# A change to a kernel

A Trainium2 kernel in raw Bass. Each change is traced through the code before it is run; then its result is given, and at the end why.

## The inputs

From the reference program:

~~~python
D_MODEL = 2048
BATCH = 1
SEQ = 256
DEPTH = 2
N_A_LAYERS = DEPTH // 2
N_B_LAYERS = DEPTH - N_A_LAYERS
SSM_WIDTH = D_MODEL // 2
SSM_GROUP = 16
SSM_GROUPS = SSM_WIDTH // SSM_GROUP
SSM_STATE = 64
DT_MIN = 0.001
DT_MAX = 0.1
N_HEADS = 16
HEAD_DIM = 128
N_KV_HEADS = 4
HEADS_PER_KV = N_HEADS // N_KV_HEADS
ATTN_WIDTH = N_HEADS * HEAD_DIM
KV_WIDTH = N_KV_HEADS * HEAD_DIM
N_BRANCH = 3
CMP_BLOCK = 32
CMP_STRIDE = 16
SEL_BLOCK = 64
N_SELECT = 16
WINDOW = 512
Q_BLOCK = 64
B_IN_WIDTH = ATTN_WIDTH * (1 + N_BRANCH) + N_BRANCH * N_HEADS
LN_EPS = 1e-5
DEEPNORM_ALPHA = (2 * DEPTH) ** 0.25
DEEPNORM_BETA = (8 * DEPTH) ** -0.25
MASK_VALUE = -1e30
FORCE_SCORE = 1e6
DEPTH_2 = 1
EPS = 1e-6
CHUNK = 64
A_HEADS = 8
A_DK = 128
A_DV = 128
A_WIDTH = A_HEADS * A_DV
B_QK_HEADS = 4
B_V_HEADS = 8
B_DK = 128
B_DV = 128
B_WIDTH = B_V_HEADS * B_DV
CONV = 4
B_CONV_CH = 2 * B_QK_HEADS * B_DK + B_WIDTH
MIX_WIDTH = A_WIDTH + B_WIDTH
P_HEADS = 8
N_KEYS = 128
P_DKEY = 256
def setup_inputs(seed=0):
    out = dict(first_inputs(seed))
    for name, value in second_inputs(seed + 1).items():
        if name != "x":
            out[name + "_2"] = value
    return out
def setup_inputs(seed=0):
    import zlib
    import numpy as np
    out = dict(_drawn_inputs(seed))
    spreads = {}
    factors = {'a_lam_re': 64.0,
     'a_lam_im': 29.016,
     'a_log_dt': 31.488,
     'a_b_re': 34.808,
     'a_b_im': 36.864,
     'a_c_re': 34.184,
     'a_c_im': 34.304,
     'a_b_glu': 61.037,
     'cmp_pos_k': 64.0,
     'cmp_pos_v': 8.0,
     'hgrn_norm_g_2': 57.886,
     'gdn_norm_g_2': 58.392,
     'final_norm_g_2': 24.596,
     'ffn_norm_g_2': 19.873}
    for name, (base, spread) in spreads.items():
        noise = np.random.default_rng([zlib.crc32(name.encode()), seed]).standard_normal(out[name].shape)
        drawn = base * np.exp(spread * noise) if base else spread * noise
        out[name] = jnp.asarray(drawn.astype(out[name].dtype))
    for name, factor in factors.items():
        out[name] = (out[name] * factor).astype(out[name].dtype)
    return out
~~~

## The kernel

This version passes the check below. Parts that the changes do not touch are left out, as marked.

~~~python
import itertools
from collections import namedtuple
from contextlib import ExitStack
import numpy as np
import concourse.bass as bass
from concourse import mybir
F32 = mybir.dt.float32
F32R = mybir.dt.float32r
BF16 = mybir.dt.bfloat16
U32 = mybir.dt.uint32
ALU = mybir.AluOpType
ACT = mybir.ActivationFunctionType
AX = mybir.AxisListType
P = 128
T = 256
# ... lines 16 to 22 left out
BANKS = 3
BANK = 512
# ... lines 25 to 29 left out
NCMP, CSTRIDE, CBLOCK = (T - 32) // 16 + 1, 16, 32
# ... lines 31 to 33 left out
ALPHA = 4.0 ** 0.25
# ... lines 35 to 46 left out
AT_B_OUT = AT_B_IN + N_B_IN
# ... lines 48 to 82 left out
Stage = namedtuple("Stage", "sync tensor scalar vector gpsimd last_rows last_squares", defaults=(None,) * 3)
# ... lines 84 to 86 left out
    before = c - SLOTS
# ... lines 88 to 93 left out
    def __call__(self, ins, sem=None):
        sem = self.own if sem is None else sem
# ... lines 96 to 99 left out
class Kernel:
    def __init__(self, nc, ctx, ins, out):
        self.nc, self.ctx, self.ins, self.out, self.part = nc, ctx, ins, out, []
# ... lines 103 to 109 left out
        self.bank_free = self.sem("bank_free")
        self.cleared = self.sem("semaphores_cleared")
        (self.rows_done, self.rows_drained, self.first_in, self.normed, self.turned, self.flattened, self.x_high,
         self.x_low, self.x_packed) = (self.sem("next_" + n) for n in
                                       "rows_done rows_drained first_pieces normed turned flattened x_high x_low "
                                       "x_packed".split())
        self.kept = []
        self.issued = 0
        self.vstep, self.astep, self.gstep = self.sem("vector_step"), self.sem("scalar_step"), self.sem("pool_step")
# ... lines 119 to 122 left out
        self.part = []
    def sem(self, name):
        handle = self.nc.alloc_semaphore(name)
        self.part.append(handle)
        return handle
    def owned(self):
        own, self.part = self.part, []
# ... lines 130 to 139 left out
    def at(self, off, n):
        assert WORK0 + off + n <= MEM, (off, n)
        return self.mem[:, WORK0 + off:WORK0 + off + n]
    def split_x(self, low, at=0, n=KC * T):
        return self.rounded[:, X_HIGH + at:X_HIGH + at + n], self.at(low, n // 2).bitcast(BF16)
    def split_small(self, low, n, at=0):
# ... lines 146 to 151 left out
    def stepper(self, eng, own):
        key = id(own)
        if key not in self.steps:
            self.steps[key] = Steps(eng, own)
        self.steps[key].eng = eng
        return self.steps[key]
    def stream(self, sp, upto, ahead=RAW):
        upto = min(PIECES * upto + ahead, PIECES * AT_EXPERTS + RAW)
        while self.issued < upto:
# ... lines 161 to 164 left out
            src = self.ins[name]
            groups = (end - i) // RAW
            if i >= RAW and groups >= 2 and not PIECES * AT_GLU <= i < PIECES * AT_A_OUT:
                with sp.Fori(0, groups) as g:
                    for j in range(RAW):
                        sp.wait_ge(self.low_done, g * RAW + (i + j - RAW + 1))
                        sp.dma_start(self.raw(ring(i + j) % RAW),
                                     src[bass.ds(g * RAW + (i + j + shift), 1)].rearrange("a p n -> (a p) n")
                                     ).then_inc(self.landed[ring(i + j) % RAW], 16)
                self.issued += groups * RAW
            else:
                if i >= RAW:
                    sp.wait_ge(self.low_done, i - RAW + 1)
                sp.dma_start(self.raw(ring(i) % RAW), src[source(i) + shift]).then_inc(self.landed[ring(i) % RAW], 16)
# ... lines 179 to 217 left out
        t, part = divmod(c, PIECES)
# ... lines 219 to 242 left out
    def split_and_drain(self, eng, first, n, split, emit=None):
        def pieces(c, g):
            for part in range(PIECES):
                split(eng, PIECES * (first + c) + part, g, PIECES * BANKS)
# ... lines 247 to 283 left out
class FirstTile:
# ... lines 285 to 291 left out
        for part in range(PIECES):
# ... lines 293 to 295 left out
    def turn(self, pe, src, tt, h):
        k = self.k
        pe.wait_ge(k.normed, 4 * self.index + 2 * tt + h + 1)
        for q in (2 * h, 2 * h + 1):
            if tt:
                pe.wait_ge(k.flattened, 8 * self.index + q + 1)
            for i in range(4):
                at = tt * D + (4 * q + i) * P
                mm = k.nc.tensor.transpose(k.ps[:, self.banks[q], i * P:(i + 1) * P], src[:, at:at + P], k.ident)
            mm.then_inc(k.turned, 1)
# ... lines 306 to 320 left out
    def flatten(self, act, tt, q):
        k = self.k
        act.wait_ge(k.turned, 8 * self.index + 4 * tt + q + 1)
# ... lines 324 to 343 left out
class Residual:
# ... lines 345 to 351 left out
        at = PIECES * (self.first + j)
        return range(at + (0 if j else RAW), at + PIECES)
    def drained(self, j):
        return self.first + j + 1 + BANKS
    def fetch(self, sp, upto):
        for i, (to, name, layer) in enumerate(self.loads):
            self.k.stream(sp, self.first + 2 + 2 * i, ahead=0)
            src = self.k.ins[name]
            sp.dma_start(to, src if layer is None else src[layer]).then_inc(self.rows_in, 16)
# ... lines 361 to 368 left out
        for part in range(2):
# ... lines 370 to 400 left out
    def last_rows(self, dve, v, tt):
        k, n = self.k, self.n
        t = self.first + n - 1
        at = tt * D + (n - 2) * 256
# ... lines 405 to 416 left out
        at = tt * D + (n - 1) * 256
# ... lines 418 to 427 left out
        else:
            out.then_inc(k.bank_free, 1)
            dve.wait_ge(k.bank_free, self.drained(n - 1))
# ... lines 431 to 434 left out
        at = tt * D + j * 256
        a(self.k.nc.scalar.activation(self.stats[:, 64:320], self.dst[:, at:at + 256], ACT.Square,
                                      accum_out=self.stats[:, self.n * tt + j:self.n * tt + j + 1]), self.squared)
    def last_squares(self, act, a, tt):
# ... lines 439 to 443 left out
        else:
            act.wait_ge(k.bank_free, self.drained(self.n - 1))
# ... lines 446 to 454 left out
    def high(self, act):
        k, n = self.k, self.n
        a = k.stepper(act, k.astep)
        def squares(j):
            act.wait_ge(k.bank_free, self.drained(j))
# ... lines 460 to 467 left out
    def low(self, dve):
        k, n = self.k, self.n
        v = k.stepper(dve, k.vstep)
        def rows(a, j):
            return a.rearrange("p (a n) -> p a n", a=TT)[:, :, j * 256:(j + 1) * 256]
        for j in range(n):
            for c in self.pieces(j):
                k.low(dve, c)
            if 0 < j < n - 1:
# ... lines 477 to 482 left out
                if self.scale != 1.0:
                    dve.wait_ge(k.bank_free, self.drained(j - 1))
# ... lines 485 to 490 left out
STEP = 4
# ... lines 492 to 500 left out
def s5_mixer(k):
# ... lines 502 to 505 left out
    names = "lr li ldt dt lrdt x r half mag sh am1 inv t0 t1 m2 m4 dec p0 p1 p2 p3 zero".split()
# ... lines 507 to 513 left out
    for block, of in ((cs1, "c s ns"), (power[0], "cr ci nci"), (power[1], "ar ai nai")):
        for i, name in enumerate(of.split()):
# ... lines 516 to 534 left out
    xs, z_done, g_high, g_low, sig_done, y_done, y_high, y_low = (k.sem(n) for n in (
        "x_rows z_silu g_high g_low sigmoids y_gated y_high y_low").split())
# ... lines 537 to 541 left out
    loaded, consts, bc_in, skip_in = (k.sem(n) for n in "s5_params consts_landed s5_matrices s5_channels".split())
    dt_ready, angle, trig, negated, cleared, b_in_dense, c_in_dense, dense_ready, expanded, based, coefs = (
        k.sem(n) for n in ("dt_ready angle_ready trig_ready c_negated cleared b_dense c_dense dense_ready expanded "
                           "bases coefficients").split())
# ... lines 546 to 551 left out
    powers, turned, b_copied, c_powers = (k.sem(n) for n in "b_powers b_turned b_copied c_powers".split())
    gel = k.at(S5_GEL, 2048)
    NEAR = STEP - 1
# ... lines 555 to 558 left out
    s_sum, s_read, m_sum, decay, decay_wide, m_copied, m_ready, h_ready, y_sum, gelu_done = (k.sem("s5_" + n) for n in (
        "group_sums sums_read kernels_sum decay decay_wide kernels_copied kernels_ready states_ready y_sum gelu").split())
    S_BANK, Y_BANK = (4, 0), (4, 6)
# ... lines 562 to 577 left out
    def scalar(act):
        a = k.stepper(act, k.astep)
# ... lines 580 to 598 left out
        def make_dense(out, src, sem):
            for part in range(2):
                for f in range(2):
                    ins = nc.scalar.copy(dense_of(out, part, f), own(src, part, f))
            ins.then_inc(sem, 1)
        def expand(n):
# ... lines 605 to 607 left out
            if n in (2, 3):
                act.wait_ge(turned, 4 * n)
# ... lines 610 to 616 left out
        def turned_out(l):
            for n in range(4):
                act.wait_ge(turned, 4 * l + n + 1)
# ... lines 620 to 626 left out
        def drain(t):
            act.wait_ge(k.multiplied, PIECES * (t + 1))
            dst, src = uz[:, t * BANK:(t + 1) * BANK], ps[:, t % BANKS, :]
            if t < N_A_IN // 2:
                dst = dst.rearrange("p (b l n) -> p b l n", b=2, l=STEP)
                src = src.rearrange("p (b n l) -> p b l n", b=2, l=STEP)
            nc.scalar.copy(dst, src).then_inc(k.bank_free, 1)
# ... lines 634 to 652 left out
        for h in range(2):
            for s in range(4):
                rows = slice(32 * s, 32 * s + 32)
                dst = mats[h].rearrange("p (n c) -> p n c", c=P)[rows, :, 32 * s:32 * s + 32]
                src = ps[rows, 2 + h, 0:4 * NEAR * 32].rearrange("p (n c) -> p n c", c=32)
                nc.scalar.copy(dst, src).then_inc(m_copied, 1)
# ... lines 659 to 672 left out
        for h in range(2):
            act.wait_ge(y_sum, 2 * h + 2)
            for n in range(2):
                j = 4 * h + 2 * n
                dst = gel[:, j * T:(j + 2) * T].rearrange("p (b n l) -> p b l n", b=2, l=STEP)
                src = ps[:, Y_BANK[h] + n, :].rearrange("p (b l n) -> p b l n", b=2, l=STEP)
                nc.scalar.activation(dst, src, ACT.Gelu_apprx_tanh).then_inc(gelu_done, 1)
# ... lines 680 to 700 left out
    def tensor(pe):
        def turn(l):
            src = (bb, b2)[min(l, 1)]
# ... lines 704 to 706 left out
            for n in range(4):
                if l:
                    pe.wait_ge(b_copied, 4 * (l - 1) + n + 1)
                for j in range(4):
                    at = n * BANK + j * P
                    mm = nc.tensor.transpose(ps[:, 4 + n, j * P:(j + 1) * P], src[:, at:at + P], k.ident)
                mm.then_inc(turned, 1)
# ... lines 714 to 833 left out
    def gpsimd(pool):
        g = k.stepper(pool, k.gstep)
        tt = nc.gpsimd.tensor_tensor
        for a in (bb, ct[1], ct[2], ct[3], mats[1]):
            nc.gpsimd.memset(a, 0.0).then_inc(cleared, 1)
        g(nc.gpsimd.memset(q["zero"], 0.0))
        wide = lambda a, n: a.unsqueeze(1).to_broadcast([P, n, 32])
        blocks = lambda a: a.rearrange("p (n i) -> p n i", i=32)
        of = lambda a, i: a[:, 32 * i:32 * i + 32]
        def double(src, dst):
            g(tt(blocks(p96), blocks(src), wide(of(src, 0), 3), ALU.mult))
            g(tt(q["p3"], of(src, 1), of(src, 1), ALU.mult))
            g(tt(of(dst, 0), of(p96, 0), q["p3"], ALU.subtract))
            return tt(dst[:, 32:96], p96[:, 32:96], p96[:, 32:96], ALU.add)
        pool.wait_ge(based, 1)
        g(tt(q["ns"], q["zero"], q["s"], ALU.subtract))
        g(double(cs1, cs2))
        g(tt(q["m2"], q["mag"], q["mag"], ALU.mult))
        pool.wait_ge(based, 2)
        g(tt(q["nci"], q["zero"], q["ci"], ALU.subtract), coefs)
        g(tt(q["nai"], q["zero"], q["ai"], ALU.subtract), coefs)
        g(tt(blocks(power[2]), blocks(cs2), wide(q["m2"], 3), ALU.mult), coefs)
        g(tt(blocks(p96), blocks(power[2]), wide(q["ar"], 3), ALU.mult))
        g(tt(blocks(power[3][:, 32:96]), blocks(power[1][:, 32:96]), wide(of(power[2], 0), 2), ALU.mult))
        g(tt(of(power[3], 0), of(power[2], 2), q["ai"], ALU.mult))
        g(tt(power[3], power[3], p96, ALU.add), coefs)
        g(double(cs2, cs4))
        g(tt(q["m4"], q["m2"], q["m2"], ALU.mult))
        order = lambda a: a.rearrange("p (h j s) -> p h s j", j=4, s=4)
        flat = lambda a: a.rearrange("p (h s j) -> p h s j", s=4, j=4)
        g(nc.gpsimd.tensor_copy(flat(q["dec"]), order(q["m4"])), decay)
        g(nc.gpsimd.tensor_copy(flat(level[0]), order(cs4)), coefs)
        for n in range(5):
            g(double(level[n], level[n + 1]), coefs)
    def vector(dve):
        v = k.stepper(dve, k.vstep)
# ... lines 870 to 889 left out
        for part in TWO_PI[1:]:
# ... lines 891 to 918 left out
        def turn_by(n, src, block, conjugate=False):
# ... lines 920 to 922 left out
            v(tt(out, f4(src), block[:, 0:32].unsqueeze(1).unsqueeze(3).to_broadcast([P, 2, 32, 16]), ALU.mult))
            low(1)
            v(tt(f4(tmp), f4(src), (by[:, ::-1] if conjugate else by).unsqueeze(3).to_broadcast([P, 2, 32, 16]),
# ... lines 926 to 1028 left out
    def last_rows(dve, v, tt_):
# ... lines 1030 to 1045 left out
    return Stage(sync=sync, scalar=scalar, tensor=tensor, gpsimd=gpsimd, vector=vector, last_rows=last_rows)
# ... lines 1047 to 1049 left out
ATT_SRC, GATE_LOW, ATT_OUT, OUTS = ATT + 1024, ATT + 4992, ATT + 3776, 7
# ... lines 1051 to 1065 left out
def attention(k, before):
# ... lines 1067 to 1079 left out
    src = [k.at(ATT_SRC + CBLOCK * n_cmp * i, CBLOCK * n_cmp) for i in range(2)]
# ... lines 1081 to 1091 left out
    w_in, g_sum, g_done = (k.sem("gate_" + n) for n in "weights sum done".split())
    k_in, v_in, small_in, src_ready, hid_sum, hid_out, out_sum, c_out = (k.sem("cmp_" + n) for n in (
        "k_weights v_weights small_weights raised hidden_sum hidden_gelu sum copied").split())
    (masks, c_scores, c_raised, c_exp, c_norm, s_ready, m_ready, e_ready, turned, c_turned, pt_ready, ct_ready, o_ready,
     o_read, z_ready, y_ready, full, split) = (k.sem("att_" + n) for n in (
         "masks cmp_scores cmp_raised cmp_exp cmp_norm scores_ready max_ready probs_ready turned cmp_turned "
         "turned_copied cmp_copied out_ready out_read z_ready y_ready y_turned y_high").split())
    pre, h1, moments = k.at(12288, 4096), k.at(H1, 4096), k.at(LN_ST + 48, 16)
    var, root = (k.sem("ln1_" + n) for n in "var root".split())
    def drained(s):
        return AT_KV + s + 1 + BANKS
# ... lines 1103 to 1110 left out
        at = (tile + g // 2) * BANK + kb * 256 + (g % 2) * HD
        return kv[:, at:at + HD]
    low = k.sem("att_y_low")
    tail = Residual(k, 2, AT_B_OUT, N_B_OUT, yT, k.at(H1, 4096), ALPHA, k.at(Z + 4096, 4096), k.at(LN2_ST, 96),
# ... lines 1115 to 1117 left out
    def sync(sp):
# ... lines 1119 to 1127 left out
        tail.fetch(sp, AT_IN2)
    def tensor(pe):
        at = [PIECES]
# ... lines 1131 to 1150 left out
        def turn(i):
# ... lines 1152 to 1164 left out
            mm.then_inc(turned, 1)
# ... lines 1166 to 1188 left out
        for part in range(PIECES - 1):
# ... lines 1190 to 1195 left out
        for part in range(PIECES):
            tile.products(pe, 1, part)
        small_product(k, tile.flat, w_gate, 48, 64, ps[:, 3, :], 1).then_inc(g_sum, 1)
        for n, p in enumerate(AT_HID):
# ... lines 1200 to 1204 left out
            for l in range(16 * part, 16 * part + 16):
                mm = nc.tensor.matmul(ps[:, 4 + i, 0:n_cmp], w1[i][:, l * P:(l + 1) * P],
                                      src[i][:, l * n_cmp:(l + 1) * n_cmp], start=(l == 0), stop=(l == CBLOCK - 1))
# ... lines 1208 to 1219 left out
        for j in range(HEADS // 2):
            upto(AT_CSCORES + PIECES * j)
            pe.wait_ge(c_out, 2)
            pe.wait_ge(k.bank_free, drained(N_KV + j))
# ... lines 1224 to 1248 left out
        tail.part(pe, 0, low, 2)
# ... lines 1250 to 1252 left out
        tail.part(pe, 1, low, 4)
# ... lines 1254 to 1256 left out
        tail.part(pe, 2, low, 6)
        tail.part(pe, 3, low, 8)
        tail.multiply(pe)
    def scalar(act):
        a = k.stepper(act, k.astep)
        at = [PIECES]
# ... lines 1263 to 1276 left out
        def exps(i):
# ... lines 1278 to 1280 left out
            if i >= 2:
                act.wait_ge(turned, i - 1)
# ... lines 1283 to 1287 left out
        def copy(i):
            tt, h = STEPS[i]
            act.wait_ge(turned, i + 1)
# ... lines 1291 to 1304 left out
        def silu(m, b0, b1):
            act.wait_ge(k.bank_free, drained(N_KV + 8 + 3 * m + b1 - 1))
# ... lines 1307 to 1318 left out
        for part in range(PIECES):
# ... lines 1320 to 1339 left out
        for p in range(AT_STEP[0], n_pieces + 1):
# ... lines 1341 to 1352 left out
            if p in AT_Z:
                silu(AT_Z.index(p), 0, 3)
            if p == n_pieces - 2:
                drain(N_ATT - 2)
                silu(HEADS // 2 - 1, 0, 2)
        def y_high(j):
            act.wait_ge(full, j + 1)
            act.wait_ge(k.multiplied, first + n_pieces - 3 + j // 2)
            nc.scalar.copy(mh[:, j * BANK:(j + 1) * BANK], ps[:, Y_BANKS[j], :]).then_inc(split, 1)
        tail.first_high(act)
# ... lines 1363 to 1365 left out
        silu(HEADS // 2 - 1, 2, 3)
        for j in range(3, 8):
            y_high(j)
        tail.high(act)
    def vector(dve):
        v = k.stepper(dve, k.vstep)
        tt_ = nc.vector.tensor_tensor
        at = [PIECES]
# ... lines 1374 to 1377 left out
        def raise_source(i):
            dve.wait_ge(small_in, 64)
            dve.wait_ge(k.bank_free, drained(2 * i + 1))
            tiles = kv[:, 2 * i * BANK:(2 * i + 2) * BANK].rearrange("p (h t) -> p h t", t=T)
            places = src[i].rearrange("p (l h b) -> p l h b", l=CBLOCK, h=KVH)
# ... lines 1383 to 1437 left out
        for tt in range(TT):
            before.last_rows(dve, v, tt)
# ... lines 1440 to 1445 left out
        for part in range(PIECES):
# ... lines 1447 to 1482 left out
        def y_low(j):
            dve.wait_ge(split, j + 1)
            tt_(ml[:, j * BANK:(j + 1) * BANK], ps[:, Y_BANKS[j], :], mh[:, j * BANK:(j + 1) * BANK].bitcast(F32),
                ALU.subtract).then_inc(low, 1)
        tail.first_low(dve)
# ... lines 1488 to 1494 left out
        tail.low(dve)
    return Stage(sync=sync, tensor=tensor, scalar=scalar, vector=vector, last_rows=tail.last_rows)
BDK = 128
MIX_LOW, H3 = 32768, 34816
FFN_G, FFN_ST, FIN_SQ = 4096, 6144, 6656
H2, MIX = 0, 4096
AF, AQ, AI = 8192, 10240, 12288
PRB, QKV, TOK = 14336, 18432, 22528
CM, UM, TM, QM = 14336, 6144, 18432, 20480
NM, AM, QKT = 26624, 28672, 30720
MASKS, GDN_SMALL, BA, W_BETA, BETA_LOW = 32768, 34176, 34752, 34784, 35040
# ... lines 1506 to 1517 left out
def second_mixers(k, before):
# ... lines 1519 to 1524 left out
    ln_var, ln_root, h2_ready, rows_summed, msq_ready, rms_root = (k.sem("ln2_" + n) for n in (
        "var root rows sums means rms_root").split())
    tile = FirstTile(k, 1, xT, k.at(FLAT2, 4096), k.at(FIRST2, 4096), (4, 5, 6, 7), PACKED2)
    first, n_pieces = PIECES * AT_IN2, PIECES * N_IN2
    w, ba = k.at(W_BETA, KC * 16), k.at(BA, 32)
    src, qkv, tok, cw = k.at(PRB, 4096), k.at(QKV, 4096), k.at(TOK, 4096), k.at(GDN_SMALL, 64)
# ... lines 1531 to 1534 left out
    small = {name: sm[:, 16 + 16 * i:32 + 16 * i] for i, name in enumerate(
        "beta x relu low ex g gc ekd egc bg ss rs root na".split())}
# ... lines 1537 to 1541 left out
    m3 = lambda a: a.rearrange("p (n s) -> p n s", s=P)
    h3 = lambda a: a.rearrange("p (h d) -> p h d", h=BVH)
    half = lambda a, f: a[:, f * 1024:(f + 1) * 1024]
    wide = lambda b: ps[:, b:b + 2, :].rearrange("p b n -> p (b n)")
    tok4 = tok.rearrange("p (t c d) -> p t c d", t=TT, d=P)
    qk4 = tok4[:, :, 0:8, :]
    v_of = lambda tt: tok[:, tt * D + 1024:(tt + 1) * D]
    spread = lambda name, tt: small[name][:, tt * 8:tt * 8 + 8].unsqueeze(2).to_broadcast([P, BVH, P])
    aq, af = k.at(AQ, 2048), k.at(AF, 2048)
    qa, ka, hb, ktok, en = (k.at(o, 2048) for o in (QA, KA, HB, KTOK, EN))
    reset = k.at(RESET, 1024)
    st = [k.at(HG_ST + 1024 * i, 1024) for i in range(2)]
    att = [k.at(HG_ATT + 1024 * i, 1024) for i in range(2)]
    fac, lg, tri = k.at(HG_FAC, 64), k.at(HG_LG, 64), k.at(HG_TRI, CH)
    lb, oml = lg[:, 48:56], lg[:, 56:64]
    chunks = lambda a: a.rearrange("p (n c) -> p n c", c=CH)
    gains, nst, sq = k.at(GAINS, 256), k.at(NORM_ST, 160), k.at(SQ, 1024)
    z = [k.at(ZA, 2048), k.at(ZB, 2048)]
# ... lines 1560 to 1567 stand in the diff
         "gc_rows rows_read diffs exps small_exp values_scaled").split())
    (kk_sum, n_ready, c_ready, q_sum, q_copied, du_sum, t_done, u_done, first_turned, u_turned, qk_sum, qk_read) = (k.sem("gs_" + n) for n in (
        "kk_sum n_ready c_ready q_sum q_copied du_sum t_done u_done c0_turned u_turned qk_sum qk_read").split())
    (vn_sum, vn_ready, kd_ready, o_sum, s_sum, s_ready, ks_sum, r_ready, qs_sum, qs_read, o0_out, o1_out) = (
        k.sem("go_" + n) for n in (
            "values_sum values kd_ready out_sum state_sum state ks_sum r_ready qs_sum qs_read out0_copied out1").split())
    (lb_exp, sig, f_ready, logged, centred, exps, scaled, kturned, kt_ready, att_ready, att_masked, ds_ready,
     ho_ready, hs_ready, fac_in, ho_copied) = (k.sem("hg_" + n) for n in (
         "lb_ready sigmoids f_ready log_f centred exps scaled turned k_tokens att_ready att_masked ds_ready "
         "out_ready state_ready fac_in out_copied").split())
    head_squared = k.sem("gg_head_squares")
    squared, mean, root, gated, full, split = (k.sem("gn_" + n) for n in
                                               "squares means roots gated mix_turned mix_high".split())
    def drained(s):
        return AT_IN2 + s + 1 + BANKS
    def kind(n):
        return "channel" if n < 16 * PIECES else "token"
    low = k.sem("mix_low")
    tail = Residual(k, 3, AT_OUT2, N_OUT2, mixT, k.at(H2, 4096), 1.0, k.at(H3, 4096), k.at(FFN_ST, 320),
                    ((k.at(FFN_G, 2048), "ffn_norm_g_2", None),))
    MIX_TURN, MIX_BANKS = (0, 1, 2, 4, 5, 3, 6, 7), (4, 5, 6, 7, 3, 4, 5, 6)
    def sync(sp):
        tile.fetch(sp)
        sp.dma_start(w, k.ins["w_beta"]).then_inc(w_in, 16)
        sp.dma_start(cw, k.ins["conv_w"]).then_inc(conv_in, 16)
# ... lines 1593 to 1599 left out
        tail.fetch(sp, AT_WQ)
    def tensor(pe):
        at = [PIECES]
# ... lines 1603 to 1611 left out
        def turn(n):
            b, tt = divmod(n, 2)
            bank = 4 + n if n < 4 else 3
            pe.wait_ge(silu, 4 * b + 4)
            if n < 4:
                pe.wait_ge(gr_read, 1)
            else:
                pe.wait_ge(copied, n)
            for j in range(4):
                c = 4 * b + j
                mm = nc.tensor.transpose(ps[:, bank, j * P:(j + 1) * P], qkv[:, c * T + tt * P:c * T + tt * P + P],
                                         k.ident)
            mm.then_inc(turned, 1)
# ... lines 1625 to 1639 left out
        for part in range(PIECES):
# ... lines 1641 to 1645 left out
        for part in range(PIECES):
            tile.products(pe, 1, part)
        small_product(k, tile.flat, w, 16, 16, ps[:, 3, :], 1).then_inc(b_sum, 1)
# ... lines 1649 to 1663 left out
        pe.wait_ge(copied, 4)
# ... lines 1665 to 1761 left out
        pe.wait_ge(k.bank_free, drained(19))
# ... lines 1763 to 1806 left out
        tail.part(pe, 0, low, 2)
        for i in range(5, 8):
            turn_mix(i)
        tail.part(pe, 1, low, 6)
        tail.part(pe, 2, low, 6)
        tail.part(pe, 3, low, 8)
        tail.multiply(pe)
    def scalar(act):
        a = k.stepper(act, k.astep)
        at = [PIECES]
        def drain(s):
            act.wait_ge(k.multiplied, first + PIECES * (s + 1))
            bank = ps[:, (AT_IN2 + s) % BANKS, :]
            if s < 20:
                base = PRB + 512 * s if s < 8 else (AF, AQ, AI)[s // 4 - 2] + 512 * (s % 4)
                if s == 0:
                    act.wait_ge(conv_in, 16)
                for j in (2 * s, 2 * s + 1) if s < 8 else ():
                    nc.scalar.mul(qkv[:, j * T:(j + 1) * T], bank[:, (j % 2) * T:(j % 2) * T + T],
                                  cw[:, 4 * j + 3:4 * j + 4])
                ins = nc.scalar.copy(k.at(base, 512), bank)
            else:
                dst = z[1 if s < 24 else 0].rearrange("p (t n) -> p t n", t=TT)
                ins = nc.scalar.activation(dst[:, :, 256 * (s % 4):256 * (s % 4) + 256],
                                           bank.rearrange("p (t n) -> p t n", t=TT), ACT.Silu)
            ins.then_inc(k.bank_free, 1)
        def upto(p):
            for n in range(at[0], min(p + HIGH_AHEAD, n_pieces)):
                k.high(act, first + n)
                if n >= PIECES + HIGH_AHEAD and (n - HIGH_AHEAD) % PIECES == 0:
                    drain((n - HIGH_AHEAD) // PIECES - 1)
# ... lines 1838 to 1847 stand in the diff
            act.wait_ge(turned, n + 1)
            nc.scalar.copy(tok[:, tt * D + b * BANK:tt * D + (b + 1) * BANK],
                           ps[:, 4 + n if n < 4 else 3, :]).then_inc(copied, 1)
        def head_squares(n):
            b, tt = divmod(n, 2)
            act.wait_ge(gr_sum, 1)
            act.wait_ge(copied, n + 1)
            for j in range(4):
                at, own = tt * 8 + 4 * b + j, tt * D + b * BANK + j * P
                nc.scalar.activation(xt[:, at * P:(at + 1) * P], tok[:, own:own + P], ACT.Square,
                                     accum_out=small["ss"][:, at:at + 1]).then_inc(head_squared, 1)
        def square(tt, h):
            own = k.half_row(tt, h)[0]
            act.wait_ge(h2_ready, 2 * tt + h + 1)
            a(nc.scalar.activation(xn[:, own], h2[:, own], ACT.Square,
                                   accum_out=row_sums[:, 2 * tt + h:2 * tt + h + 1]), rows_summed)
        def mean_root(tt):
# ... lines 1865 to 1879 left out
        for part in range(PIECES):
            tile.high(act, part)
            upto(part + 1)
        for part in range(PIECES):
            tile.pack(act, nc.scalar.copy, part)
        upto(AT_BETA + 1)
        act.wait_ge(b_sum, 1)
# ... lines 1887 to 1899 left out
        convolved(0)
# ... lines 1901 to 1908 left out
        convolved(1)
# ... lines 1910 to 1913 left out
        convolved(2)
        head_squares(0)
        upto(21)
        convolved(3)
# ... lines 1918 to 1929 left out
        convolved(4)
        upto(31)
        convolved(5)
# ... lines 1933 to 1936 left out
        for lv in range(1, NL):
            for f in range(2):
# ... lines 1939 to 1942 left out
                if i in (3, 5):
                    upto(AT_LEVELS + 2 * i + 1)
                    convolved(6 + i // 4)
# ... lines 1946 to 1960 left out
        act.wait_ge(k.bank_free, drained(11))
# ... lines 1962 to 1996 left out
            for n in range(2):
                a(nc.scalar.copy(mix[:, tt * D + n * BANK:tt * D + (n + 1) * BANK], ps[:, 6 + n, :]), ho_copied)
            squares(0, tt)
        upto(AT_CHUNKS + CHUNK_GAP * HG_CH)
        roots(0)
        upto(n_pieces)
        for s in range((n_pieces - 1 - HIGH_AHEAD) // PIECES, N_IN2 - 1):
            drain(s)
        def mix_high(i):
            b = MIX_TURN[i]
            act.wait_ge(full, i + 1)
            act.wait_ge(k.multiplied, first + n_pieces - 3 + b // 2)
            nc.scalar.copy(mh[:, b * BANK:(b + 1) * BANK], ps[:, MIX_BANKS[i], :]).then_inc(split, 1)
        tail.first_high(act)
        for i in range(3):
            mix_high(i)
        drain(N_IN2 - 1)
# ... lines 2014 to 2033 stand in the diff
        at = [PIECES]
        def upto(p):
            for n in range(at[0], min(p + LOW_AHEAD, n_pieces)):
                k.low(dve, first + n)
# ... lines 2038 to 2045 stand in the diff
            for n in range(3):
                s = 3 - n
                v(stt(out=y[:, s:], in0=x[:, 0:T - s], scalar=wj[n], in1=y[:, s:], op0=ALU.mult, op1=ALU.add),
                  conv if n == 2 else None)
        def by_product(dst, f, b):
            two = half(dst, f).rearrange("p (h r s) -> p h r s", h=BQH, r=2)
            return tt_(two, ps[:, b, :].rearrange("p (h s) -> p h s", h=BQH).unsqueeze(2).to_broadcast(
                [P, BQH, 2, P]), two, ALU.mult)
        def level_mask(lv, f):
            mask = levels[:, lv * P:(lv + 1) * P].unsqueeze(1).to_broadcast([P, 8, P])
            v(tt_(m3(half(cm, f)), m3(half(nm, f)), mask, ALU.mult), c_ready)
        g, b, g_x = k.at(LN2_G, 2048), k.at(LN2_B, 2048), k.at(RMS_G, 2048)
        def mean_square(tt):
            dve.wait_ge(rows_summed, 2 * tt + 2)
            v(tt_(msq[:, tt:tt + 1], row_sums[:, 2 * tt:2 * tt + 1], row_sums[:, 2 * tt + 1:2 * tt + 2], ALU.add))
            v(ts_(msq[:, tt:tt + 1], msq[:, tt:tt + 1], 1.0 / D, EPS, ALU.mult, ALU.add), msq_ready)
        def scale_rows(tt):
# ... lines 2063 to 2072 left out
        before.last_rows(dve, v, 0)
        k.norm_moments(v, k.at(LN2_ST, 96), 48, moments, 0, ln_var)
        layer_norm(0)
        before.last_rows(dve, v, 1)
# ... lines 2077 to 2083 left out
        for part in range(PIECES):
# ... lines 2085 to 2117 left out
        dve.wait_ge(conv_in, 16)
# ... lines 2119 to 2153 left out
        convolve(10)
        dve.wait_ge(copied, 4)
        dve.wait_ge(head_squared, 16)
        v(ts_(small["ss"], small["ss"], EPS, None, ALU.add), ss_in)
        upto(27)
        dve.wait_ge(ss_root, 1)
        v(nc.vector.reciprocal(small["rs"], small["root"]))
        q_rs = th(small["rs"])[:, :, 0:4]
        v(ts_(q_rs, q_rs, float(BDK) ** -0.5, None, ALU.mult))
        for tt in range(TT):
            v(tt_(qk4[:, tt], qk4[:, tt], small["rs"][:, tt * 8:tt * 8 + 8].unsqueeze(2).to_broadcast([P, 8, P]),
                  ALU.mult), normed)
            upto(27)
        convolve(11)
        upto(30)
        for f in range(2):
            dve.wait_ge(kk_sum, f + 1)
# ... lines 2171 to 2177 stand in the diff
        for f in range(2):
            v(tt_(m3(half(tm, f)), eye, m3(half(cm, f)), ALU.subtract), t_done)
            upto(34 + f)
        for f in range(2):
            dve.wait_ge(first_turned, f + 1)
            v(tt_(m3(half(um, f)), eye, m3(wide(4 + 2 * f)), ALU.subtract), u_done)
            level_mask(1, f)
            upto(36 + f)
        for lv in range(1, NL):
            for f in range(2):
                i = 2 * (lv - 1) + f
                upto(AT_LEVELS + 2 * i)
                if lv > 1:
                    dve.wait_ge(u_turned, i - 1)
                    v(nc.vector.tensor_copy(half(tm, f), wide(6)), t_done)
                dve.wait_ge(du_sum, i + 1)
                v(tt_(half(um, f), half(um, f), wide(4), ALU.subtract), u_done)
                if lv < NL - 1:
                    upto(AT_LEVELS + 2 * i + 1)
                    level_mask(lv + 1, f)
                if i == 1:
                    for tt in range(TT):
                        dve.wait_ge(qk_sum, tt + 1)
                        v(by_product(am, tt, 6 + tt), qk_read)
                if i in (0, 2, 3):
                    convolve(12 + max(0, i - 1))
                if i in (8, 9):
                    tt = i - 8
                    dve.wait_ge(copied, 8)
                    v(tt_(tok4[:, tt, 8:16, :], tok4[:, tt, 8:16, :],
                          small["beta"][:, tt * 8:tt * 8 + 8].unsqueeze(2).to_broadcast([P, 8, P]), ALU.mult),
                      v_scaled)
                if i == 10:
                    kt = tok[:, 512:1024].rearrange("p (h d) -> p h d", h=BQH).unsqueeze(2).to_broadcast(
                        [P, BQH, 2, P])
                    ek = small["ekd"][:, 0:8].rearrange("p (h r) -> p h r", r=2).unsqueeze(3).to_broadcast(
                        [P, BQH, 2, P])
                    v(tt_(kd.rearrange("p (h r d) -> p h r d", h=BQH, r=2), kt, ek, ALU.mult), kd_ready)
        upto(AT_READ)
        dve.wait_ge(ks_sum, 1)
        v(tt_(h3(r), h3(wide(6)), spread("bg", 1), ALU.mult))
        v(tt_(r, v_of(1), r, ALU.subtract), r_ready)
        dve.wait_ge(qs_sum, 1)
        v(tt_(h3(oq), h3(wide(4)), spread("egc", 1), ALU.mult), qs_read)
        upto(AT_OUT1 - 1)
# ... lines 2223 to 2248 left out
        for f in range(2):
            upto(AT_OUT1 + 13 + 2 * f)
            dve.wait_ge(k.bank_free, drained(15))
# ... lines 2252 to 2276 left out
        def gate(i, tt, at=0, n=1024):
# ... lines 2278 to 2305 left out
        dve.wait_ge(k.bank_free, drained(23))
# ... lines 2307 to 2314 left out
            upto(AT_CHUNKS + CHUNK_GAP * HG_CH + 4 + tt)
        upto(n_pieces)
        def gates_of(n):
            dve.wait_ge(k.bank_free, drained(24 + n))
            for tt in range(TT):
                gate(0, tt, 256 * n, 256)
        def mix_low(i):
            b = MIX_TURN[i]
            dve.wait_ge(split, i + 1)
            tt_(ml[:, b * BANK:(b + 1) * BANK], ps[:, MIX_BANKS[i], :],
                mh[:, b * BANK:(b + 1) * BANK].bitcast(F32), ALU.subtract).then_inc(low, 1)
        for n in range(3):
            gates_of(n)
        tail.first_low(dve)
        for i in range(3):
            mix_low(i)
        gates_of(3)
# ... lines 2332 to 2338 stand in the diff
WG, HN_LOW, YACC = 0, 32768, H3
QRY, SUBK, SC, CAND = 8192, 12288, 14336, 18432
TOPS = 22528
LOWEST = -3.0e38
LEAD, HELD = 16, 5
STORED = LEAD - HELD
HELD_BANK = (2, 3, 4, 5, 0)
PER_GROUP = 4
GATE_GROUPS = T // PER_GROUP
E1T, E2T, GT = (YACC + T * i for i in range(3))
GROWS, GCOLS, GDIST = YACC + 768, YACC + 2304, YACC + 3840
GATE_BANK = (6, 7, 1)
CANDS = 80
SECTIONS = ((0, 0, 2, 16), (32, 2, 2, 8), (48, 4, 4, 4), (64, 8, 8, 2))
def sixteen(k, v, values, out, index):
    vector = k.nc.vector
    v(vector.max(out[:, 0:8], values))
# ... lines 2356 to 2359 left out
def peer(k, before):
# ... lines 2361 to 2364 left out
    k.spilled, f_mean, f_root = (k.sem("fn_" + n) for n in "rows_spilled means roots".split())
    tile = FirstTile(k, 2, hT, k.at(FLAT3, 4096), k.at(FIRST3, 4096), (4, 5, 6, 7), PACKED3)
    final, f_rows = k.at(10240, 4096), k.at(8192, 2048)
    fin_in, fin_squared, fin_mean, fin_root, fin_recip, fin_scaled, out_first, out_second, out_stored = (
        k.sem("fin_" + n) for n in "rows squares means roots reciprocals scaled first second stored".split())
# ... lines 2370 to 2376 left out
    at = lambda i, n=512: k.at(TOPS + 512 * i, n)
# ... lines 2378 to 2394 left out
    keys_in, copied, sums, raised, e_done, chosen, turned, e_out, indexed, spread = (k.sem("pq_" + n) for n in (
        "keys copied sums raised exps chosen turned turned_out indices_ready values_spread").split())
    dist = [k.at(GDIST + P * b, P) for b in range(2)]
    rows_ready, last_row, third_row, cols_ready, product, placed, merged = (k.sem("gm_" + n) for n in (
        "rows_ready last_row_ready third_row_ready cols_ready product placed merged").split())
    stored, gelu_done, gated, g_high, g_low, y_full, y_free, reloaded = (k.sem("ex_" + n) for n in (
        "stored gelu_done gated g_high g_low y_full y_free rows_reloaded").split())
# ... lines 2402 to 2405 left out
    PER = 2 * PIECES * BODY
# ... lines 2407 to 2435 left out
    def sync(sp):
        def load(c, tile, part, m=0, looped=False):
            sp.wait_ge(k.low_done, m * PER + (c - RAW + 1))
            at_ = PIECES * tile + part
            src = (k.ins["experts"][bass.ds(m * PER + at_, 1)].rearrange("a p n -> (a p) n") if looped
                   else k.ins["experts"][at_])
            sp.dma_start(k.raw(c % RAW), src).then_inc(k.landed[c % RAW], 16)
# ... lines 2443 to 2466 left out
    def tensor(pe):
        def scores(h):
            pe.wait_ge(k.bank_free, AT_WQ + h + 1 + BANKS)
            if h >= 5:
                pe.wait_ge(copied, h - 4)
# ... lines 2472 to 2477 left out
        def up_piece(c, part, bank, m=0, looped=False, early=False):
# ... lines 2479 to 2507 left out
        def turn(i):
            pe.wait_ge(chosen, i + 1)
            if i == 0:
                pe.wait_ge(copied, PH)
# ... lines 2512 to 2514 left out
            mm.then_inc(turned, 1)
# ... lines 2516 to 2566 left out
        for part in range(PIECES - 1):
# ... lines 2568 to 2571 left out
        for part in range(PIECES):
# ... lines 2573 to 2596 left out
    def scalar(act):
        a = k.stepper(act, k.astep)
# ... lines 2599 to 2602 left out
        def copy(h):
            act.wait_ge(sums, h + 1)
            nc.scalar.copy(sc.rearrange("p (t n) -> p t n", t=TT)[:, :, h * 256:(h + 1) * 256],
                           ps[:, 3 + h % 5, :].rearrange("p (t n) -> p t n", t=TT)).then_inc(copied, 1)
# ... lines 2607 to 2668 left out
        for part in range(PIECES):
# ... lines 2670 to 2732 left out
    def vector(dve):
        v = k.stepper(dve, k.vstep)
        tt_, ts_ = nc.vector.tensor_tensor, nc.vector.tensor_scalar
# ... lines 2736 to 2742 left out
        def best_keys(h):
            dve.wait_ge(copied, h + 1)
# ... lines 2745 to 2747 left out
        for tt in range(TT):
            before.last_rows(dve, v, tt)
# ... lines 2750 to 2760 left out
        for part in range(PIECES):
            k.low(dve, PIECES * (AT_WQ + 1) + part)
            tile.low(dve, part)
        for h in range(2, PH):
            for n in range(PIECES):
                k.low(dve, PIECES * (AT_WQ + h) + n)
                if h >= 3:
                    if n == 0:
                        dve.wait_ge(copied, h - 2)
                    best_row(h - 3, n)
        low(2)
        dve.wait_ge(copied, PH - 2)
# ... lines 2773 to 2797 left out
        def pick(n, op, dst):
# ... lines 2799 to 2808 left out
            for src, to in ((hits, pairs), (pairs, fours), (fours, eights)):
                two = src.rearrange("p (m two i) -> p m two i", two=2, i=TOPK)
                v(tt_(r3(to), two[:, :, 0, :], two[:, :, 1, :], ALU.add))
                if src is hits:
# ... lines 2813 to 2830 left out
        for i, dst in enumerate((e2t, e1t, gt)):
            dve.wait_ge(turned, i + 1)
# ... lines 2833 to 2920 left out
        for part in range(PIECES):
# ... lines 2922 to 2925 left out
        for part in range(1, PIECES):
# ... lines 2927 to 2930 left out
        at = slice(D + 3 * BANK, 2 * D)
# ... lines 2932 to 2935 left out
    def gpsimd(pool):
        pool.wait_ge(e_out, 3)
        for n in range(GATE_GROUPS):
            b, t = n % 3, n * PER_GROUP + PER_GROUP - 2
            if n >= 3:
                pool.wait_ge(product, n - 2)
            nc.gpsimd.tensor_scalar(rows[b][:, 2 * P:3 * P], k.iota, e1t[:, t:t + 1], gt[:, t:t + 1], ALU.is_equal,
                                    ALU.mult).then_inc(third_row, 1)
    return Stage(sync=sync, tensor=tensor, scalar=scalar, vector=vector, gpsimd=gpsimd)
def program(k):
# ... lines 2946 to 2950 left out
    third = second_mixers(k, second)
    third_sems = k.owned()
    k.hand_on(second_sems)
    last = peer(k, third)
    with k.nc.Block() as block:
        @block.sync
        def _(sp):
# ... lines 2958 to 2960 left out
            third.sync(sp)
# ... lines 2962 to 2964 left out
        def _(pe):
            first.tensor(pe)
            second.tensor(pe)
            pe.wait_ge(k.cleared, 1)
            third.tensor(pe)
            pe.wait_ge(k.cleared, 2)
            last.tensor(pe)
        @block.scalar
        def _(act):
            first.scalar(act)
            second.scalar(act)
            act.wait_ge(k.cleared, 1)
            third.scalar(act)
            act.wait_ge(k.cleared, 2)
            last.scalar(act)
        @block.gpsimd
        def _(pool):
# ... lines 2982 to 2988 stand in the diff
            first.vector(dve)
            second.vector(dve)
            dve.wait_ge(k.cleared, 1)
            third.vector(dve)
            dve.wait_ge(k.cleared, 2)
            last.vector(dve)
def host_arrays(v):
    f = np.float32
    v = {name: np.asarray(a) for name, a in v.items()}
    def tiles(w, width):
        kk, n = w.shape
        w = w.reshape(PIECES, kk // P // PIECES, P, n // width, width).transpose(3, 0, 2, 1, 4)
        return w.reshape(PIECES * (n // width), P, PIECE)
    def rows(a):
        n, m = a.shape
        return a.reshape(n // P, P, m).transpose(1, 0, 2).reshape(P, -1)
    def spread(a):
# ... lines 3006 to 3065 left out
def build(nc, shapes):
    ins = {name: nc.dram_tensor(name, shape, F32, kind="ExternalInput").ap() for name, shape in shapes.items()}
# ... lines 3068 to 3078 left out
~~~

## The check

Each version is built for the chip and then run in the instruction-level simulator with its race detector on. The run must end, and the outputs must be finite and agree with the reference within bounds. A version can fail by a data race, a semaphore race, a deadlock, NaN or inf, wrong values, a read of memory that it has not written, or a refusal by the build. The simulator fills memory that was never written with NaN and refuses most reads of bytes that still belong to an earlier tile. The race detector takes semaphore waits and drains, with what follows from them, as order. Queue order serves between TensorE's matmuls and transposes, except in the row-tile case below; on another engine it does not order a compute instruction's write after an earlier compute instruction's read, whatever the distance. It also counts as data races, when nothing orders them, two engines on one PSUM bank and 32-partition quadrant, reads included; two matmuls from different row tiles of one tiling mode into one bank and quadrant; and two Pool instructions in which different Q7 cores both read or both write the same 16 partitions, the cores being counted from each operand's start partition. A wait on an engine's compute instruction covers its earlier compute instructions. Most reads of SBUF or PSUM bytes last written under another tensor's name are refused, padding included.

## Change 1, to the kernel above

~~~diff
--- before.py
+++ after.py
@@ -1560,8 +1560,8 @@
     mixT = mh, ml = k.split_x(MIX_LOW)
     w_in, b_sum, ba_ready, conv_in, masks_in, row_in, lb_in, gains_in = (k.sem("mx_" + n) for n in (
         "beta_weights beta_sum beta_copied conv_weights masks rows lower_bounds gains").split())
-    conv, conv_pool, silu, turned, copied = (k.sem("cv_" + n) for n in
-                                             "convolved convolved_on_pool silu turned copied".split())
+    conv, silu, turned, copied = (k.sem("cv_" + n) for n in
+                                             "convolved silu turned copied".split())
     (beta_exp, soft_in, soft_exp, soft_add, soft_ln, a_exp, ss_in, ss_root, normed, qk_turned, qk_copied, gc_in, gc_sum,
      gc_copied, gb_ready, gr_sum, gr_read, d_ready, d_exp, e_ready, v_scaled) = (k.sem("gg_" + n) for n in (
          "beta low exp one_plus log a_exp squares roots normed qk_turned qk_copied g_ready gc_sum gc_copied g_spread "
@@ -1838,10 +1838,7 @@
             at[0] = max(at[0], min(p + HIGH_AHEAD, n_pieces))
         def convolved(s):
             for j in (2 * s, 2 * s + 1):
-                if j % 4 == 3:
-                    act.wait_ge(conv_pool, j // 4 + 1)
-                else:
-                    act.wait_ge(conv, j - j // 4 + 1)
+                act.wait_ge(conv, j + 1)
                 nc.scalar.activation(qkv[:, j * T:(j + 1) * T], qkv[:, j * T:(j + 1) * T], ACT.Silu).then_inc(silu, 1)
         def turn_out(n):
             b, tt = divmod(n, 2)
@@ -2014,20 +2011,6 @@
         for i in range(3, 8):
             mix_high(i)
         tail.high(act)
-    def gpsimd(pool):
-        g = k.stepper(pool, k.gstep)
-        tt_ = nc.gpsimd.tensor_tensor
-        part = k.at(W_BETA, T)
-        pool.wait_ge(conv_in, 16)
-        pool.wait_ge(b_sum, 1)
-        for j in range(3, 16, 4):
-            pool.wait_ge(k.bank_free, drained(j // 2))
-            x, y = src[:, j * T:(j + 1) * T], qkv[:, j * T:(j + 1) * T]
-            wj = [cw[:, 4 * j + n:4 * j + n + 1] for n in range(4)]
-            for n in range(3):
-                s = 3 - n
-                g(tt_(part[:, s:], x[:, 0:T - s], wj[n].to_broadcast([P, T - s]), ALU.mult))
-                g(tt_(y[:, s:], y[:, s:], part[:, s:], ALU.add), conv_pool if n == 2 else None)
     def vector(dve):
         v = k.stepper(dve, k.vstep)
         tt_, ts_, stt = nc.vector.tensor_tensor, nc.vector.tensor_scalar, nc.vector.scalar_tensor_tensor
@@ -2038,8 +2021,6 @@
             at[0] = max(at[0], min(p + LOW_AHEAD, n_pieces))
         def convolve(j):
             upto(2 * j + 6 - j % 2)
-            if j % 4 == 3:
-                return
             dve.wait_ge(k.bank_free, drained(j // 2))
             x, y = src[:, j * T:(j + 1) * T], qkv[:, j * T:(j + 1) * T]
             wj = [cw[:, 4 * j + n:4 * j + n + 1] for n in range(4)]
@@ -2171,7 +2152,6 @@
             v(by_product(nm, f, 4 + f), n_ready)
         upto(31)
         eye = k.ident.unsqueeze(1).to_broadcast([P, 8, P])
-        dve.wait_ge(conv_pool, 2)
         for f in range(2):
             level_mask(0, f)
             upto(32 + f)
@@ -2332,7 +2312,7 @@
         for i in range(3, 8):
             mix_low(i)
         tail.low(dve)
-    return Stage(sync=sync, tensor=tensor, scalar=scalar, gpsimd=gpsimd, vector=vector, last_rows=tail.last_rows,
+    return Stage(sync=sync, tensor=tensor, scalar=scalar, vector=vector, last_rows=tail.last_rows,
                  last_squares=tail)
 def token_head(k, base, tt, h):
     return k.at(base + (h // 2) * BANK + tt * 256 + (h % 2) * P, P)
@@ -2982,7 +2962,6 @@
             first.gpsimd(pool)
             k.clear(pool, first_sems, PIECES * (AT_KV + 2))
             k.clear(pool, second_sems, PIECES * (AT_IN2 + 2))
-            third.gpsimd(pool)
             last.gpsimd(pool)
         @block.vector
         def _(dve):
~~~

### Trace

1. The diff, hunk by hunk.
 - Semaphore unpacking: `conv_pool` is removed; `conv, silu, turned, copied` remain, four names for four strings.
 - Scalar `convolved(s)`: the wait for channel tile j becomes `conv >= j + 1` for every j. Before, j % 4 == 3 waited on `conv_pool >= j // 4 + 1` and the others on `conv >= j - j // 4 + 1`.
 - `second_mixers.gpsimd` is removed: three multiply and add pairs on Pool for j = 3, 7, 11, 15, with scratch `part` at `W_BETA`, and waits on `conv_in`, `b_sum` and `bank_free`.
 - Vector `convolve(j)`: the early `return` for j % 4 == 3 is removed.
 - Vector, before `level_mask(0, f)`: `dve.wait_ge(conv_pool, 2)` is removed.
 - `Stage(...)` loses `gpsimd`, and `third.gpsimd(pool)` is removed from the program.

2. Name consistency. `Stage` has defaults of None for its last three fields, and the order is `sync tensor scalar vector gpsimd last_rows last_squares`, so `gpsimd` may be absent. Its only printed caller for the third stage is removed. No printed line still uses `conv_pool`.

3. Waits that leave with the Pool block: `conv_in >= 16`, `b_sum >= 1`, `bank_free >= drained(j // 2)`. On Vector, `dve.wait_ge(conv_in, 16)` stands before the convolutions, and `convolve` has its own `bank_free` wait. `b_sum` guarded Pool's overwrite of the weights at `W_BETA` after the matmul read them. That scratch is gone, so nothing needs the guard.

4. Operands of the moved work. `scalar_tensor_tensor` takes x from SBUF at `PRB`, the `[P, 1]` scalar from `cw`, and `in1` from `qkv`. Shapes for n = 0, 1, 2: s = 3, 2, 1, so `x[:, 0:253]` meets `y[:, 3:]`, then 254 and 255 columns. This is the same form as the other j values, legal for SBUF operands on Vector.

5. Does dropping `conv_pool >= 2` expose `src`? `CM` is 14336, equal to `PRB`, and spans 2048 columns, which are x tiles 0 to 7. Pool read tiles 3 and 7 there, so Vector's `level_mask` writes had to wait for Pool. After the change those reads belong to Vector itself, through `v(...)`. A later Vector write after an earlier read needs a wait that covers the read, or an explicit drain; the body of `Steps.__call__`, which may hold such a wait, is left out. However, the last instruction of each `convolve` increments `conv`, and the chain through `convolved`, `silu`, `turned` and `copied` meets Vector's `dve.wait_ge(copied, 4)`. `copied` 4 needs `turn(3)`, which has `pe.wait_ge(silu, 8)`, and with in-order Scalar waits that implies `conv >= 8`, thus tiles 0 to 7 if the calls ascend. That closes the overwrite.

6. Now the counts on `conv`. The producer is `conv if n == 2 else None`, one increment per `convolve(j)` call that reaches its end. The consumer for j = 0 needs 1, for j = 7 needs 8, for j = 11 needs 12, and for j = 15 needs 16. So all sixteen j must be called on Vector. Which calls are printed? `convolve(10)`, then `convolve(11)` after the q/k scaling, then in the level loop:
 `if i in (0, 2, 3): convolve(12 + max(0, i - 1))`.
 The calls for j below 10 lie in left-out lines.

7. The level loop by hand, with `i = 2 * (lv - 1) + f`.
 - i = 0: 12 + max(0, -1) = 12. `convolve(12)`.
 - i = 1: no call.
 - i = 2: 12 + 1 = 13.
 - i = 3: 12 + 2 = 14.
 - i = 4, which would give 15, is not in the tuple, and no other call stands in the loop, which is printed whole.
 So the loop gives three increments. If 0 to 11 each gave one, `conv` is 12 before the loop, 13 after i = 0, 14 after i = 2 and 15 after i = 3. It stays at 15. Before the change this was right: tile 15 was Pool's fourth tile, and j = 14 waited for 14 - 3 + 1 = 12 increments, that is 0..14 without 3, 7, 11.

8. The consumer of tile 15. Scalar's level loop has `if i in (3, 5): convolved(6 + i // 4)`: i = 3 gives `convolved(6)` with j = 12, 13, waits 13 and 14, both met after Vector's i = 2. i = 5 gives `convolved(7)` with j = 14, wait 15, met after Vector's i = 3, then j = 15, `act.wait_ge(conv, 16)`. Nothing printed supplies the sixteenth increment.

9. Could a left-out line supply it? Calls after the loop are too late: at i = 8 Vector runs `dve.wait_ge(copied, 8)`. `copied` 8 comes from `turn_out(7)`, which waits `turned >= 8`; `turn(7)` has b = 3 and `pe.wait_ge(silu, 16)`; `silu` 16 is the activation of j = 15, behind the stuck wait. A call before `convolve(10)` would mean `upto(2*15 + 6 - 1)` = `upto(35)` ahead of the printed `convolve(10)` with `upto(26)`, and the old code would have gained nothing from it. The printed sequence of 10, 11, 12, 13, 14 ascends, and the later `upto(27)` and `upto(30)` would be idle after such a call. Lines 2119 to 2153 are not shown, but nothing printed points to it.

10. How far do the engines get? Scalar stops at i = 5, and Vector's `dve.wait_ge(du_sum, i + 1)` or at the latest `copied >= 8` stops it. NL is large enough, as `if i == 10` in the same loop shows. If the left-out lines also omitted j = 3 or 7, as a Pool share would permit, the count would fall short earlier and the same kind of stop would follow sooner. In both cases Scalar waits on Vector's `conv`, and Vector waits on what Scalar gives.

11. Does another fault come first? The values of tiles 3, 7 and 11 are computed with the same formula, after `drained(j // 2)`. If no early call is missing, ascending calls keep each threshold `conv >= j + 1` matched to its tile. Pool goes on to `last.gpsimd`, which waits `e_out >= 3`, so it touches nothing early.

12. Weighing. The move is sound in operands and in the dropped guards, but the printed level loop calls `convolve` for 12, 13 and 14 only, while Scalar now needs 16 increments of `conv`. This is certain on every schedule unless an unseen earlier call exists. The forecast is a hang in the third stage at `act.wait_ge(conv, 16)`, with Vector held at or before `copied >= 8`.

Verdict before the run: it deadlocks (chance of passing: 4 in 100).

### Result

The version deadlocked.

~~~text
DeadlockException: Deadlock detected!
simulate(): machine quiescent with 19 timeline(s) still parked — deadlock:
  core 0 I-11575: parked on SemWait { wait: SyncWait { sync_type: semaphore, id: 243, ant_name: Some("gs_q_copied"), wait_mode: sem_ge_imm, wait_value: Some(7), wait_reg: None }, receive_overhead_ns: 12 }
  core 0 I-28125: parked on SemWait { wait: SyncWait { sync_type: semaphore, id: 214, ant_name: Some("cv_convolved"), wait_mode: sem_ge_imm, wait_value: Some(16), wait_reg: None }, receive_overhead_ns: 8 }
  core 0 I-32067: parked on SemWait { wait: SyncWait { sync_type: semaphore, id: 175, ant_name: Some("pq_turned_out"), wait_mode: sem_ge_imm, wait_value: Some(3), wait_reg: None }, receive_overhead_ns: 35 }
[cut]
~~~

## Trying a fix

Steps 6 to 8 found it: `cv_convolved` parked at 16 is the wait for j = 15, and `gs_q_copied` at 7 is likely the tensor engine behind stopped Scalar. Since the wait for 15 passed, tiles 0 to 14 all counted. Only `convolve(15)` is missing; i = 4 already maps to it.

~~~diff
--- before.py
+++ after.py
@@ -2180,5 +2180,5 @@
                         dve.wait_ge(qk_sum, tt + 1)
                         v(by_product(am, tt, 6 + tt), qk_read)
-                if i in (0, 2, 3):
+                if i in (0, 2, 3, 4):
                     convolve(12 + max(0, i - 1))
                 if i in (8, 9):
~~~

At i = 4 the expression gives 12 + 3 = 15, so `conv` reaches 16 before Scalar's `convolved(7)` at i = 5 needs it. The call waits on nothing that Scalar gives after that point: `upto(35)` is already behind, since `upto(36 + f)` ran, and `drained(7)` is long met. The remaining risk is a race over memory whose order came from the removed Pool waits, which the deadlock could have hidden; the printed chain through `silu` and `copied` makes that small. Chance of passing: 90 in 100.

The patched version passed the check.

The run confirms that `convolve(15)` at i = 4 supplies the missing increment in time, and that the removed Pool waits hid no second fault that the check can see. The patched version was not run on a chip. The patch cures the fault: tile 15 is now convolved, where a lowered wait would have left it undone. It gives up no part of the change, and no other printed place needs mending.

## Why change 1 failed

The rule comes from the code: a wait for at least a count is met only if the calls that really run produce that many increments, and the threshold moved to `conv` together with the work. Before the change, tile 15 was protected by Pool's fourth increment of `conv_pool`, so Vector's tuple of indices could rightly stop at i = 3.

On a chip (not run) the wait would hang too; the Trainium skill's page "Debugging Trainium Hangs" names unsatisfiable semaphore waits as a usual cause.

The trace in hindsight. The forecast was right, and steps 7 and 8 decided it. Steps 5 and 6 leaned on left-out lines for the calls below `convolve(10)`, and step 9 inferred that no earlier call supplied j = 15. The value parked on `conv` settles both: the wait for 15 was met, and the sixteenth increment was missing. That also closes step 10's doubt about an omitted j = 3 or 7. The entry on `pq_turned_out` fits step 11's account of Pool. The patched version shows that one more call was enough.

To carry over. When work shared between two engines is moved to one, list every call that now must produce an increment, including calls picked by a tuple of loop indices, and compare the total with the highest wait on that semaphore. See too that no call that a wait needs stands behind that same wait.
